# A change to a kernel

A Trainium2 kernel in raw Bass. Each change is traced through the code before it is run; then its result is given, and at the end why.

## The inputs

From the reference program:

~~~python
D_MODEL = 1024
BATCH = 1
SEQ = 512
DEPTH = 1
CHUNK = 64
POOL_WIDTH = D_MODEL // 2
POOL_GROUPS = 4
POOL_GROUP_DIM = POOL_WIDTH // POOL_GROUPS
POOL_WINDOWS = (2, 4, 8, 16)
CONV_WIDTH = D_MODEL // 2
CONV_K = 31
D_FF = 4 * D_MODEL
IN_COLS = POOL_WIDTH + 2 * CONV_WIDTH + 2 * D_MODEL
EPS = 1e-6
NSA_HEADS = 8
NSA_KV_GROUPS = 2
NSA_HPG = NSA_HEADS // NSA_KV_GROUPS
NSA_HEAD_DIM = 64
N_NSA_BRANCH = 3
CMP_LEN = 32
CMP_STRIDE = 16
CMP_HIDDEN = 128
SLC_LEN = 64
SLC_TOPK = 16
WINDOW = 512
Q_BLOCK = 128
FORCE_SCORE = 1.0e4
GLA_HEADS = 4
GLA_DK = 64
GLA_DV = 128
GLA_GATE_RANK = 16
GLA_GATE_TAU = 16.0
GLA_CHUNK = 64
ROPE_THETA = 500000.0
ROPE_DIM = NSA_HEAD_DIM // 4
D_FF_2 = (8 * D_MODEL + 3 * 256 - 1) // (3 * 256) * 256
NEG_INF = -1e30
NSA_Q_COLS = NSA_HEADS * NSA_HEAD_DIM
NSA_KV_COLS = N_NSA_BRANCH * 2 * NSA_KV_GROUPS * NSA_HEAD_DIM
NSA_GATE_COLS = NSA_HEADS * N_NSA_BRANCH
GLA_QK_COLS = GLA_HEADS * GLA_DK
GLA_V_COLS = GLA_HEADS * GLA_DV
def setup_inputs(seed=0):
    out = dict(first_inputs(seed))
    for name, value in second_inputs(seed + 1).items():
        if name != "x":
            out[name + "_2"] = value
    return out
def setup_inputs(seed=0):
    import zlib
    import numpy as np
    out = dict(_drawn_inputs(seed))
    spreads = {}
    factors = {'conv_b': 2.851,
     'conv_ln_b': 5.95,
     'norm_mix_2': 6.48,
     'cmp_pe_k_2': 8.0,
     'cmp_pe_v_2': 38.038,
     'cmp_k_w1_2': 3.97,
     'cmp_k_w2_2': 4.038,
     'gla_gate_b_2': 5.708,
     'gla_norm_2': 8.0,
     'norm_ffn_2': 17.057}
    for name, (base, spread) in spreads.items():
        noise = np.random.default_rng([zlib.crc32(name.encode()), seed]).standard_normal(out[name].shape)
        drawn = base * np.exp(spread * noise) if base else spread * noise
        out[name] = jnp.asarray(drawn.astype(out[name].dtype))
    for name, factor in factors.items():
        out[name] = (out[name] * factor).astype(out[name].dtype)
    return out
~~~

## The kernel

This version passes the check below. Parts that the changes do not touch are left out, as marked.

~~~python
import itertools
import numpy as np
import concourse.bass as bass
from concourse import mybir
from contextlib import ExitStack
P = 128
T = 512
D = 1024
KT = D // P
TT = T // P
POOL_G = 4
CONV_K = 31
# ... lines 13 to 77 left out
def build(nc, a, out):
# ... lines 79 to 81 left out
    def at(name, shape, dt, kb):
        return nc.alloc_sbuf_tensor_at(name, [P] + shape, dt, offset=16512 + int(kb * KB))
# ... lines 84 to 91 left out
    CB = 96
    IDENT = at("ident", [P], f32, CB)
# ... lines 94 to 103 left out
    SB = 105
    SQ = [at(f"sq{i}", [T], f32, SB + 2 * i) for i in range(2)]
    HS = [at(f"h_now{i}", [T], f32, SB + 4 + 2 * i) for i in range(2)]
    SQA, RS, RSTD = (at(n, [T], f32, SB + 8 + 2 * j) for j, n in enumerate(("sq_sum", "root", "rstd")))
    ROOTR, RSTDR = at("root_rows", [P], f32, SB + 10), at("rstd_rows", [P], f32, SB + 10.5)
# ... lines 109 to 126 left out
    SG = [at(f"glu_tanh{i}", [T], f32, SB + 4 + 2 * i) for i in range(2)]
# ... lines 128 to 132 left out
    MRAW = [at(f"mlp_raw{i}", [KT, SLAB], f32, kb) for i, kb in enumerate((64, R1 + 56, 48))]
    MLO = [at(f"mlp_lo{i}", [KT, SLAB], f32r, kb) for i, kb in enumerate((64, R1 + 56, 48))]
    MHI = [at(f"mlp_hi{i}", [KT, SLAB], f32r, kb) for i, kb in enumerate((72, 56))]
    MSUM = [at(f"mlp_sums{i}", [3, 4, P], f32, kb) for i, kb in enumerate((80, R1 + 82))]
    MSUML = [at(f"mlp_sums_lo{i}", [3, 4, P], f32r, kb) for i, kb in enumerate((80, R1 + 82))]
    MSUMH = [[at(f"mlp_sums_hi{i}", [2, 4, P], f32r, kb), at(f"mlp_last_sum_hi{i}", [1, 4, P], f32r, kb2)]
             for i, (kb, kb2) in enumerate(((86, 90), (SB + 8, R1 + 64)))]
# ... lines 140 to 143 left out
    RL = [at(f"relu{i}", [T], f32, SB + 4 + 2 * i) for i in range(2)]
    SMRAW, SMW = at("small_raw", [KT, P], f32, SB + 4), at("small_hi_and_lo", [KT, P], f32r, R1 + 82)
    PAIR32 = at("identity_pair", [32], f32, CB + 3.5)
    UHI, ULO = at("u_hi", [KT, T], f32r, R1), at("u_lo", [KT, T], f32r, R1 + 16)
    FF = [at(f"f_now{i}", [T], f32, SB + 2 * i) for i in range(2)]
    G = [nc.alloc_psum_tensor(f"gemm{i}", [P, T], f32) for i in range(4)]
    M = [nc.alloc_psum_tensor(f"misc{i}", [P, T], f32) for i in range(4)]
    ctx = ExitStack()
    sems = {}
    def S(name):
        if name not in sems:
            sems[name] = ctx.enter_context(nc.semaphore(name))
        return sems[name]
# ... lines 157 to 219 left out
    def lo_of(s):
        return EARLY_LO[EARLY[s]] if s in EARLY else MLO[(s - ML) % 3] if in_mlp(s) else WLO[SLOT[s]]
    def f_hi(t):
        return FHI[:, t % F_RING, :] if t < 5 * F_RING else FHI_END[:, t - 5 * F_RING, :]
    def f_lo(t):
        return FLO[:, t % F_RING, :] if t < 5 * F_RING else FLO_END[:, t - 5 * F_RING, :]
    UP_ORDER = (1, 6, 7, 5, 2, 4, 3)
    UP_JOINS = 9
    UP_U2, UP_U3, UP_U4, UP_C22, UP_C11, UP_C21, UP_RELU0, UP_C12, UP_RELU1 = range(1, 10)
    def up_done(u, p):
        return S("products"), 7 * (u - FIRST7) + UP_ORDER.index(p) + 1
    def up_joined(u, n):
        return S("joined"), UP_JOINS * (u - FIRST7) + n
    def up_copied(u):
        return S("copied"), u - FIRST7 + 1
    def up_bank(u, p):
        return M[(7 * (u - FIRST7) + UP_ORDER.index(p)) % 4]
    def up_read(u, p):
        return up_copied(u) if p == 1 else up_joined(u, {6: UP_U2, 7: UP_U3, 5: UP_C22, 2: UP_C11, 4: UP_C21, 3: UP_C12}[p])
    def up_part(sem, u, n):
        return S(sem), 3 * (u - FIRST7) + n
    def part(t, s):
        return t[:, 0:6, :] if s >= PH["fdown2"][0] else t[:]
    def col(name, j=0, h=False):
        return PV[:, ROW0[name] + j:ROW0[name] + j + 1]
    def tiles(ap):
        return ap.rearrange("(k p) c -> p k c", p=P)
    w_in, w_po, w_co, w_o = (tiles(a[n][0]) for n in ("w_in", "w_pool_out", "w_conv_out", "w_o"))
    w_up, w_down = tiles(a["w_up"][0]), tiles(a["w_down"][0])
    ds = bass.ds
    block = ctx.enter_context(nc.Block())
    CONST_DMAS = 7
    def small_groups(t, c0):
        return [t[:, :, 0:64].rearrange("p k (a x) -> p k a x", x=32)[:, :, :, c0:c0 + 16], t[:, :, 64 + 2 * c0:96 + 2 * c0]]
    ONEB, GTH, GATES = at("one", [1], f32, CB + 8), at("gate_tanh_small", [TT, 24], f32, CB + 8.125), at("gates", [TT, 24], f32, CB + 8.5)
    EL = at("gla_chunk_decay", [2, TT], f32, CB + 8.875)
    W1 = [at(f"cmp_w1_{i}", [16, P], f32, R1 + 8 * i) for i in range(2)]
    A = at("gla_attn", [GLA_H, T], f32, R1 + 16)
    OSB = at("gla_out", [GLA_H, T], f32, R1 + 16)
    RG = at("gla_gate", [GLA_H, T], f32, R1 + 24)
    QG, KG = at("q_gla", [2, T], f32, R1 + 32), at("k_gla", [2, T], f32, R1 + 36)
    VG = at("v_gla", [TT, GLA_H, GLA_DV], f32, R1 + 40)
    CUM, SMALL = at("log_decay", [2, T], f32, R1 + 48), at("lr_and_gates", [T], f32, R1 + 52)
    LEVM = at("level_masks", [LEVELS + 1, P], mybir.dt.uint8, R1 + 54)
    LEV32 = at("level_masks32", [LEVELS + 1, P], f32, R1 + 55)
    QL, KL = at("q_level", [2, T], f32, R1 + 55), at("k_level", [2, T], f32, R1 + 59)
    QLS, KLS = [at("q_level_even", [2, T], f32, R1), QL], [at("k_level_even", [2, T], f32, R1 + 4), KL]
    KG_TURNED = KLS[0][:, :, T // 2:T].rearrange("p j (r n) -> p j r n", n=P)
    RESET = at("chunk_start", [T], f32, R1 + 59)
    RS4 = at("gla_roots", [T], f32, R1 + 56)
    SQH = [SQ[0][:], SQ[1][:], KL[:, 0, :], KL[:, 1, :]]
    ONE32 = at("one_32nd", [P], f32, CB + 6.5)
    ST = at("gla_state", [2, 3, GLA_DV], f32, R1 + 63)
    KTOK = at("k_tokens", [TT, GLA_H * GLA_DK], f32, SB + 4)
    VS = [at(f"v_stage{i}", [T], f32, SB + 10 + 2 * i) for i in range(2)]
    QR, QT = at("q_raw", [4, T], f32, R1 + 66), at("q_rope", [4, T], f32, R1 + 32)
    KR, VT = at("k_rope", [2, T], f32, R1 + 74), at("v_tokens", [2, TT, P], f32, R1 + 78)
    RAWC = at("kv_cmp_raw", [2, T], f32, R1 + 82)
    RK = at("k_swapped", [2, T], f32, SB + 10)
    COS, SIN = at("cos", [T], f32, SB + 8), at("sin", [T], f32, R1 + 86)
    OBHI, OBLO = at("ob_hi", [4, T], f32r, R1 + 40), at("ob_lo", [4, T], f32r, R1 + 48)
    WINDOWS_DONE = (0 + 1 + 2 + 3) + (N_UP - FIRST7) + 3 + 16
    ZP = at("cmp_windows", [2, 16, 2 * 32], f32, R1 + 48)
    PES = at("cmp_positions_swapped", [2, 16], f32, R1 + 58)
    VBD = at("v_cmp_blocks", [2, 4 * HD], f32, R1 + 82)
    W2 = [at(f"cmp_w2_{i}", [HD], f32, CB + 6 + 0.25 * i) for i in range(2)]
    HT, HX = at("cmp_tanh", [P], f32, R1 + 64.5), at("cmp_hidden", [P], f32, R1 + 65)
# ... lines 287 to 293 stand in the diff
    FS = [at(f"o_factor{i}", [2], f32, R1 + 86.5 + 0.0625 * i) for i in range(2)]
    OAHI, OALO = at("oa_hi", [4, T], f32r, R1 + 66), at("oa_lo", [4, T], f32r, R1 + 56)
    AHI, ALO = at("ffn_in_hi", [8, 4, T // 2], f32r, R1), at("ffn_in_lo", [8, 4, T // 2], f32r, R1 + 32)
    ASUM = at("ffn_in_sums", [4, 4, T // 2], f32, R1 + 48)
    FRAW = [at(f"ffn_raw{i}", [KT, SLAB], f32, kb) for i, kb in enumerate((R1 + 64, 48, 64))]
    FLO_ = [at(f"ffn_lo{i}", [KT, SLAB], f32r, kb) for i, kb in enumerate((R1 + 64, 48, 64))]
    FHI_ = [at(f"ffn_hi{i}", [KT, SLAB], f32r, kb) for i, kb in enumerate((56, 72))]
    FSUM = [at(f"ffn_sums{i}", [3, 4, P], f32, kb) for i, kb in enumerate((R1 + 72, 80))]
    FSUML = [at(f"ffn_sums_lo{i}", [3, 4, P], f32r, kb) for i, kb in enumerate((R1 + 72, 80))]
    FSUMH = [at(f"ffn_sums_hi{i}", [3, 4, P], f32r, kb) for i, kb in enumerate((R1 + 78, 88))]
    XGN, FUP = at("x_gained_pair", [2, T], f32, R1 + 72), at("ffn_up", [2, T], f32, R1 + 84)
    FGATE = at("ffn_gate", [2, T], f32, SB + 4)
    JP1, JU2, JU3, JU4 = (at(n, [T // 2], f32, kb) for n, kb in (("copy_p1", 86), ("join_u2", 87), ("join_u3", 94), ("join_u4", 95)))
    ACTH, ACTL = at("ffn_act_hi", [KT, T], f32r, 16), at("ffn_act_lo", [KT, T], f32r, 32)
    OTK = at("out_tokens", [TT, D], f32, R1)
    XG = at("x_gained", [KT, T], f32, R1 + 16)
    ROOT_TOK, RSTD_TOK = at("out_root", [TT], f32, SB + 12), at("out_rstd", [TT], f32, SB + 12.5)
    SQE = at("end_squares", [2, T], f32, R1 + 82)
    END, HALF = PH["fdown_end"][2], T // 2
    GE = [G[(END + q) % 4] for q in range(4)]
    OUT_BANKS = [M[0], M[1], M[2], GE[0], GE[1], M[0], M[1], M[2]]
    OUT_AT = [1, 2, 3, 4, 5, 7, 6, 8]
    MEAN_BANKS = [M[3], GE[2]]
    X_BANKS = G + M[1:4] + [G[2]]
    X_ORDER = (2, 0, 1, 3, 4, 5, 6, 7)
    read = [S(f"misc_read{i}") for i in range(4)]
    STEPS = 8 * TT
    SCORE = [M[0:2], G[2:4]]
    PT_BANK = [(2, 2)] * (STEPS - 2) + [(2, 0)] * 2
    GATE_AHEAD, GATE_FIRST, GATE_LAST = 5, 17, 16
    SHARES = [0] + list(itertools.accumulate(2 if s and s % 8 == 0 else 1 for s in range(STEPS)))
    GATE_DONE = [GATE_FIRST + (8 * 24 - GATE_FIRST - GATE_LAST) * n // SHARES[-1] for n in SHARES]
    BLOCK_STEP = [next((n for n in range(STEPS) if GATE_DONE[n + 1] >= 24 * (bl + 1)), STEPS) for bl in range(8)]
    A_OUT_STEP = [n + 2 if n % 8 == 6 else n + 1 for n in BLOCK_STEP]
    H2, F2 = 7 * KT, 4 * KT
    SIDE = [slice(0, HALF), slice(HALF, T)]
    FFN_ROOT, FFN_RSTD = 5, 3
    SF, N_W = PH["fgate0"][0], 11
    W_SLAB = [PH[f"fgate{w}"][0] - SF for w in range(N_W)]
    SEVENS = [W_SLAB[w] + n for w in range(1, N_W) for n in range(2) if w + n != 2 or n == 0]
    GATE_N, UP_N = [[SEVENS.index(W_SLAB[w] + n) for w in range(2, N_W)] for n in range(2)]
    GATE_N, UP_N = [None, 0] + GATE_N, [None, None] + UP_N
    JOINS_TO = [sum(7 if x in UP_N else 8 for x in range(n)) for n in range(len(SEVENS))]
    SEVEN_OF = {f_: n for n, f_ in enumerate(SEVENS)}
    SPLIT_AT = [SF + sum(3 if x in SEVEN_OF else 1 for x in range(f_)) for f_ in range(N_SLABS - SF + 1)]
    TILE_HI_AT, SUMS_HI_AT = (5, 6, 7, 8, 10, 11, 13, 14), (9, 12, 15, 16)
    UP7 = N_UP - FIRST7
    PRODUCTS_0, JOINED_0, COPIED_0, SUMMED_0, PARTS_0, GAINED_0 = 7 * UP7, UP_JOINS * UP7, UP7, 3 * UP7, 4, KT
    PART_OF = {1: 1, 7: 1, 5: 2, 6: 2, 4: 2, 2: 3, 3: 3}
    LEFT_OF = {1: 0, 2: 2, 4: 3, 5: 4, 6: 5, 7: 6, 3: 7}
    ORDER = (1, 6, 7, 5, 2, 4, 3)
    U2_AT, U3_AT, U4_AT, C22_AT, C11_AT, C21_AT, C12_AT, SCALED_AT = range(1, 9)
    def done_at(n, p):
        return 7 * n + ORDER.index(p) + 1
    def joined_at(n, x):
        return S("joined"), JOINED_0 + JOINS_TO[n] + x
    def p_bank(n, p):
        return M[(done_at(n, p) - 1) % 4]
    def p_read(n, p):
        return (S("copied"), COPIED_0 + n + 1) if p == 1 else joined_at(n, {6: U2_AT, 7: U3_AT, 5: C22_AT, 2: C11_AT, 4: C21_AT, 3: C12_AT}[p])
    def sums_of(n):
        return FSUM[(n + 1) % 2], FSUMH[(n + 1) % 2], FSUML[(n + 1) % 2]
    def slab_done(f_):
        return (S("products"), PRODUCTS_0 + 7 * (SEVEN_OF[f_] + 1)) if f_ in SEVEN_OF else (S("block_full"), BLOCKS_BEFORE[SF + f_ + 1])
    ffn_raw_ready = [S("up_raw_ready1"), raw_ready[0], raw_ready[1]]
    def ffn_raw_full(f_):
        n = f_ % 3
        before = ring_pieces(n - 1, SF - 1) if n else 32 * (1 + len(range(1, N_ML, 3)))
# ... lines 362 to 513 left out
    def _(pe):
        def gemm(s, m, kts, col0, hi, lo, ready=None):
            pe.wait_ge(evac[m % 4], m // 4 + 1)
            bank, first = G[m % 4], True
            for n, kt in enumerate(kts):
                if ready:
                    ready(n)
                for w, x in ((hi_of, hi), (hi_of, lo), (lo_of, hi)):
                    last = n == len(kts) - 1 and w is lo_of
                    mm = nc.tensor.matmul(bank[:], w(s)[:, kt, col0:col0 + P], x(n), start=first, stop=last)
# ... lines 524 to 572 left out
        def mean_rows(src, start, stop, bank=M[0]):
            for j in range(TT):
                mm = nc.tensor.matmul(bank[32 * j:32 * j + 32, 0:P], INV[1024][:, 0:32], src[:, j * P:(j + 1) * P], start=start, stop=stop)
            return mm
        def spread_rstd(bank, n):
            pe.wait_ge(S("rows_inverted"), n)
            for j in range(TT):
                mm = nc.tensor.matmul(bank[:, j * P:(j + 1) * P], SEL[:, j:j + 1].broadcast_to([P, P]), RSTDR[:], start=True, stop=True)
# ... lines 581 to 655 left out
        def end_by_halves(name, hi, lo, q, first, last):
            s, m = PH[name][0] + 3, PH[name][2] + 6 + q % 2
            bank = G[m % 4] if q < 2 else M[q]
            if first == 0 and q < 2:
                pe.wait_ge(evac[m % 4], m // 4 + 1)
            for n in range(first, last):
                w, x = ((hi_of, hi), (hi_of, lo), (lo_of, hi))[n % 3]
                mm = nc.tensor.matmul(bank[:, 0:HALF], w(s)[:, n // 3, P * (q % 2):P * (q % 2) + P], x(n // 3)[:, SIDE[q // 2]],
# ... lines 664 to 674 left out
        def half_spread(half, bank):
            rows = slice(64 * half, 64 * half + 64)
            for j in range(2):
                mm = nc.tensor.matmul(bank[:, j * P:(j + 1) * P], SEL[rows, 2 * half + j:2 * half + j + 1].broadcast_to([64, P]),
# ... lines 679 to 744 left out
        def up_product(u, p):
# ... lines 746 to 752 left out
            for pair in range(4):
                (ah, al), (bh, bl) = left(p, pair), up_right(u, p, pair)
                for n, (w, x) in enumerate(((bh, ah), (bh, al), (bl, ah))):
                    mm = nc.tensor.matmul(up_bank(u, p)[:, 0:HALF], w, x, start=pair == 0 and n == 0, stop=pair == 3 and n == 2)
# ... lines 757 to 812 left out
        misc = [Count(x) for x in read]
        def take(b):
            if misc[b].n or misc[b].extra:
                misc[b].wait(pe)
            misc[b].n += 1
            return M[b]
# ... lines 819 to 862 left out
        b1 = take(1)
# ... lines 864 to 867 left out
        for j in range(2):
            rows = slice(32 * j, 32 * j + 32)
            nc.tensor.matmul(take(2 + j)[:], W2G[rows, j * P:(j + 1) * P], SMALL[rows, :], start=True, stop=True).then_inc(S("decay_in"), 1)
        gemm(s0 + 2, m0 + 4, range(KT), P, h(UHI), h(ULO))
        slab(s0 + 3, h(HHI), h(HLO), ready=h_ready(hlo))
        def to_tokens(src, bank, sem):
            for t in range(TT):
                mm = nc.tensor.transpose(bank[:, t * P:(t + 1) * P], src[:, t * P:(t + 1) * P], IDENT[:])
            mm.then_inc(S(sem), 1)
        def v_head(hd):
            pe.wait_ge(*evac_at(BLOCKS_BEFORE[s0 + 3] + hd))
            to_tokens(VS[hd % 2], take(hd), "v_T")
# ... lines 880 to 886 left out
        def level(l):
# ... lines 888 to 893 left out
            for j in range(2):
                banks = take(2 * j), take(2 * j + 1)
# ... lines 896 to 910 left out
        def v_branch(i):
            pe.wait_ge(*evac_at(BLOCKS_BEFORE[s0 + 7] + 3 + 2 * i))
            to_tokens(VS[i], take(0), "vb_T")
# ... lines 914 to 924 left out
        for j in range(2):
            to_tokens(KL[:, j, :], take(j), "k_T")
# ... lines 927 to 929 left out
        for j in range(2):
            bank = take(2 + j)
            for c in range(3):
                for q in range(2):
                    hd = 2 * j + q
                    mm = nc.tensor.matmul(bank[q * 64:q * 64 + 64, c * P:(c + 1) * P], KTOK[:, c, hd * 64:hd * 64 + 64],
# ... lines 936 to 941 left out
        for j in range(2):
            banks = take(2 * j), take(2 * j + 1)
# ... lines 944 to 956 left out
        for hd in range(GLA_H):
            pe.wait_ge(S("gla_sq_ready"), hd + 1)
            bank = take(0) if hd == 0 else bank
            nc.tensor.matmul(bank[32 * hd:32 * hd + 32, :], INV[128][:, 0:32], SQH[hd], start=True, stop=True).then_inc(S("gla_mean"), 1)
        gate_block(2)
        pe.wait_ge(S("gla_rstd"), 1)
        for hd in range(GLA_H):
            nc.tensor.matmul(take((hd + 1) % 4)[:], ONE32[32 * hd:32 * hd + 32, :], RS4[32 * hd:32 * hd + 32, :],
# ... lines 965 to 970 left out
        bank = take(2)
        for j in range(16):
            for kv in range(2):
                mm = nc.tensor.matmul(bank[64 * kv:64 * kv + 64, 0:P], ZP[:, kv, j, :], W1[kv][:, j, :], start=j == 0, stop=j == 15)
# ... lines 975 to 988 left out
        nc.tensor.transpose(take(3)[:, 0:P], HX[:], IDENT[:]).then_inc(S("hidden_T"), 1)
        gate_part(6, 0, 8)
        misc[3].wait(pe)
        bank = take(0)
        for g in range(2):
            mm = nc.tensor.matmul(bank[64 * g:64 * g + 64, 0:N_CMP], W2[0][:], HXT[:, g, 0:N_CMP], start=True, stop=True)
        mm.then_inc(S("cmp_full"), 1)
        bank = take(1)
        for g in range(2):
            mm = nc.tensor.matmul(bank[0:32, 64 * g:64 * g + 64], HXT[:, 2 + g, :], W2[1][:], start=True, stop=True)
        mm.then_inc(S("cmp_full"), 1)
        gate_part(6, 8, 12)
        misc[0].wait(pe)
        pe.wait_ge(S("masks_ready"), 1)
        banks = take(2), take(3)
        for g in range(2):
            nc.tensor.matmul(banks[g][:].rearrange("p (t h n) -> p t h n", h=4, n=32), IDENTB[:],
                             CMPMB[:].unsqueeze(2).broadcast_to([P, TT, 4, 32]), start=True, stop=False)
        for t in range(TT):
            for q in range(4):
                o = P * t + 32 * q
                for g in range(2):
                    mm = nc.tensor.matmul(banks[g][:, o:o + N_CMP], QR[64 * g:64 * g + 64, q, t * P:(t + 1) * P],
                                          KC[64 * g:64 * g + 64, 0:N_CMP], start=False, stop=t == TT - 1 and q == 3)
                    if t == TT - 1 and q == 3:
                        mm.then_inc(S("cmp_scores"), 1)
        gate_part(6, 12, 24)
        gate_block(7)
        pe.wait_ge(S("cmp_scaled"), 2)
        for t in range(TT):
            bank = take(t // 2) if t % 2 == 0 else bank
            for g in range(2):
                mm = nc.tensor.transpose(bank[:, (2 * (t % 2) + g) * P:(2 * (t % 2) + g + 1) * P],
                                         PC[:].rearrange("p t h n -> p t (h n)")[:, t, P * g:P * (g + 1)], IDENT[:])
            mm.then_inc(S("probs_T_full"), 1)
        sM, _, mM, _ = PH["merge_a"]
        def gate_matmuls(first, last):
            for x in range(first, last):
                bl, kt, n = x // 24, x % 24 // 3, x % 3
                m, s = mM + bl, sM + bl // 2
                if x % 48 == 0:
                    pe.wait_ge(S("lo_done"), s + 1)
                if x % 24 == 0:
                    if bl < 2:
                        for b in range(mM - 4, mM):
                            if b % 4 == bl:
                                pe.wait_ge(*evac_at(b))
                    else:
                        pe.wait_ge(*evac_at(m - 2))
                w, y = ((hi_of, HHI), (hi_of, HLO), (lo_of, HHI))[n]
                mm = nc.tensor.matmul(G[bl % 2][:], w(s)[:, kt, P * (bl % 2):P * (bl % 2) + P], y[:, kt, :],
                                      start=x % 24 == 0, stop=x % 24 == 23)
                if x % 24 == 23:
                    mm.then_inc(S("block_full"), 1)
        def scores(step):
            t, i, q = step // 8, step % 8 // 4, step % 4
            banks, w = SCORE[step % 2], t * P
            if step >= 2:
                pe.wait_ge(S("exp_done"), 2 * step - 2)
            for g in range(2):
                rows = slice(64 * g, 64 * g + 64)
                nc.tensor.matmul(banks[g][:, 0:w + P], QT[rows, q, w:w + P], KR[rows, i, 0:w + P],
                                 start=True, stop=True).then_inc(S("scores_full"), 1)
        def transpose_probs(step, g):
            t, q = step // 8, step % 4
            pe.wait_ge(S("probs_scaled"), 2 * step + g + 1)
            bank = take(PT_BANK[step][g])
# ... lines 1056 to 1061 stand in the diff
            else:
                take(3)
            for q in range(4):
                for g in range(2):
                    nc.tensor.matmul(M[3][HD * g:HD * g + HD, q * P:(q + 1) * P], VBD[:, g, HD * q:HD * q + HD],
                                     PCT[t // 2][:, 2 * (t % 2) + g, :], start=q == 0, stop=False)
        def values(step):
            t, i, q = step // 8, step % 8 // 4, step % 4
            misc[2].wait(pe)
            misc[0].wait(pe)
            for kb in range(t + 1):
                for g in range(2):
                    mm = nc.tensor.matmul(M[3][HD * g:HD * g + HD, q * P:(q + 1) * P], VT[:, i, kb, g * HD:g * HD + HD],
                                          PT[g][:, kb * P:(kb + 1) * P], start=False, stop=step % 8 == 7 and kb == t)
            mm.then_inc(S("pv_done"), 1)
        pe.wait_ge(S("ropes_ready"), 6)
        gate_matmuls(0, GATE_AHEAD)
        misc[0].wait(pe)
        misc[1].wait(pe)
        scores(0)
        for b in range(mM - 4, mM):
            if b % 4 >= 2:
                pe.wait_ge(*evac_at(b))
# ... lines 1085 to 1094 stand in the diff
            values(step)
        gate_matmuls(GATE_DONE[STEPS], 8 * 24)
        pe.wait_ge(S("oa_lo_ready"), TT)
        s0, _, b0, _ = PH["branch2"]
        for j in range(4):
            pe.wait_ge(S("lo_done"), s0 + j + 1)
            for b in range(4):
                if j == 0 and b in (1, 2):
                    pe.wait_ge(*evac_at(mM + 5 + b))
                hi, lo = ((OAHI, OALO), (OBHI, OBLO))[b % 2]
                gemm(s0 + j, b0 + 4 * j + b, range(4 * (b % 2), 4 * (b % 2) + 4), P * (b // 2), h(hi), h(lo))
        run("wout", h(HHI), h(HLO), ready=h_ready(H2 + KT))
        fbase = H2 + 2 * KT
        def right_of(t, tsum, p, pair):
            if p in (5, 6, 4):
                return tsum[:, (5, 6, 4).index(p), pair, :]
            c0 = P * (p in (7, 3))
            return t[:, 2 * pair + (p in (2, 3)), c0:c0 + P]
        def product(n, p):
            f_, (_, sums_hi, sums_lo) = SEVENS[n], sums_of(n)
            pe.wait_ge(S("lo_done"), SPLIT_AT[f_] + PART_OF[p])
            earlier = done_at(n, p) - 5
            if earlier >= 0:
                pe.wait_ge(*p_read(earlier // 7, ORDER[earlier % 7]))
            bank, a_ = p_bank(n, p), LEFT_OF[p]
            for pair in range(4):
                hi = right_of(FHI_[f_ % 2], sums_hi, p, pair)
                lo = right_of(FLO_[f_ % 3], sums_lo, p, pair)
                for i, (w_, x) in enumerate(((hi, AHI), (hi, ALO), (lo, AHI))):
                    mm = nc.tensor.matmul(bank[:, 0:HALF], w_, x[:, a_, pair, :], start=pair == 0 and i == 0,
                                          stop=pair == 3 and i == 2)
            mm.then_inc(S("products"), 1)
        def up_block(w, b, between=lambda k: None):
            f_, m = W_SLAB[w] + 1, PH[f"fup{w}"][2] + b
            if b == 0:
                pe.wait_ge(S("lo_done"), SPLIT_AT[f_] + 1)
            pe.wait_ge(evac[m % 4], m // 4 + 1)
            for k in range(KT):
                between(k)
                a_ = 2 * (k % 2)
                for n, (w_, x) in enumerate(((FHI_[f_ % 2], AHI), (FHI_[f_ % 2], ALO), (FLO_[f_ % 3], AHI))):
                    mm = nc.tensor.matmul(G[m % 4][:].rearrange("p (a n) -> p a n", n=HALF), w_[:, k, P * b:P * b + P],
                                          x[:, a_:a_ + 2, k // 2, :], start=k == 0 and n == 0, stop=k == KT - 1 and n == 2)
            mm.then_inc(S("block_full"), 1)
        def down_block(w, b):
            f_, m, c, j = PH[f"fpart{w}"][0] - SF, PH[f"fpart{w}"][2] + b, w // 2 - 1, w % 2
            if b == 0:
                pe.wait_ge(S("lo_done"), SPLIT_AT[f_] + 1)
            pe.wait_ge(evac[m % 4], m // 4 + 1)
            for k in range(4):
                if j == 0 and b == 0:
                    pe.wait_ge(S("hlo_ready"), fbase + 4 * c + k + 1)
                e = (4 * c + k) % KT
                for n, (w, x) in enumerate(((FHI_[f_ % 2], ACTH), (FHI_[f_ % 2], ACTL), (FLO_[f_ % 3], ACTH))):
                    mm = nc.tensor.matmul(G[m % 4][:], wide(w)[:, k, P * b:P * b + P], x[:, e, :],
                                          start=k == 0 and n == 0, stop=k == 3 and n == 2)
            mm.then_inc(S("block_full"), 1)
        def last_down(j, b, first, last):
            f_, m = PH["fdown2"][0] - SF + j, PH["fdown2"][2] + 2 * j + b
            if first == 0:
                pe.wait_ge(S("lo_done"), SPLIT_AT[f_] + 1)
                pe.wait_ge(evac[m % 4], m // 4 + 1)
            for n in range(first, last):
                k, (w, x) = n // 3, ((FHI_[f_ % 2], ACTH), (FHI_[f_ % 2], ACTL), (FLO_[f_ % 3], ACTH))[n % 3]
                if j == 0 and n % 3 == 0:
                    pe.wait_ge(S("hlo_ready"), fbase + 16 + k + 1)
# ... lines 1161 to 1165 left out
        def first_gate(b, k):
            m = PH["fgate0"][2] + b
            for n, (w_, x) in enumerate(((FHI_[0], AHI), (FHI_[0], ALO), (FLO_[0], AHI))):
                mm = nc.tensor.matmul(G[m % 4][:].rearrange("p (a n) -> p a n", n=HALF), w_[:, k, P * b:P * b + P], tile(x, k),
# ... lines 1170 to 1208 left out
        def end_block(q):
            half, b = q // 2, q % 2
            pe.wait_ge(evac[(END + q) % 4], (END + q) // 4 + 1)
            cols = slice(half * HALF, (half + 1) * HALF)
            for k in range(6):
                for n, (w, x) in enumerate(((FHI_[E_SLAB % 2], ACTH), (FHI_[E_SLAB % 2], ACTL), (FLO_[E_SLAB % 3], ACTH))):
                    mm = nc.tensor.matmul(GE[q][:, 0:HALF], w[:, k, P * b:P * b + P], x[:, k, cols],
# ... lines 1216 to 1223 left out
        def out_cols(t, ks):
            for k in ks:
                mm = nc.tensor.transpose(OUT_BANKS[2 * t + k // 4][:, (k % 4) * P:(k % 4 + 1) * P], XG[:, k, t * P:(t + 1) * P], IDENT[:])
# ... lines 1227 to 1259 left out
    def _(act):
# ... lines 1261 to 1404 left out
        def root_of_rows(n, root=None, bank=M[0]):
# ... lines 1406 to 1408 left out
            nc.scalar.activation(ROOTR[:], bank[:, 0:P], ACT.Sqrt, bias=EPSB[:]).then_inc(S("rows_rooted"), 1)
        def wo_right(b):
            act.wait_ge(S("right_full"), b + 1)
            act.wait_ge(S("sq_added"), KT)
            nc.scalar.activation(SQ[b][:, SIDE[1]], M[2 + b][:, 0:HALF], ACT.Square).then_inc(S("wo_squared"), 1)
            nc.scalar.activation(Y[:, 6 + b, SIDE[1]], M[2 + b][:, 0:HALF], ACT.Copy).then_inc(S("right_read"), 1)
# ... lines 1415 to 1472 left out
        def up_copy(u):
# ... lines 1474 to 1476 left out
            nc.scalar.activation(MP1[:], up_bank(u, 1)[:, 0:HALF], ACT.Copy).then_inc(S("copied"), 1)
# ... lines 1478 to 1590 left out
        A_(GTH[:], M[1][:, 0:TT * 32].rearrange("p (t n) -> p t n", n=32)[:, :, 0:24], ACT.Tanh, scale=0.5).then_inc(read[1], 1)
        split(4)
        for j in range(2):
            act.wait_ge(read[2 + j], 1)
# ... lines 1595 to 1607 left out
        def v_out(hd):
            act.wait_ge(S("v_T"), hd + 1)
            A_(VG[:, :, hd, :], M[hd][:].rearrange("p (c d) -> p c d", d=P), ACT.Copy).then_inc(read[hd], 1)
# ... lines 1611 to 1639 left out
        for k in range(7):
            for i in range(2):
                if k == 4 + 2 * i:
                    act.wait_ge(S("vb_T"), i + 1)
                    A_(VT[:, i, :, :], M[0][:].rearrange("p (c d) -> p c d", d=P), ACT.Copy).then_inc(read[0], 1)
# ... lines 1645 to 1668 left out
        for j in range(2):
            act.wait_ge(S("k_T"), j + 1)
            A_(KTOK[:, :, j * P:(j + 1) * P], M[j][:].rearrange("p (c d) -> p c d", d=P), ACT.Copy).then_inc(read[j], 1)
# ... lines 1672 to 1675 left out
        for hd in range(GLA_H):
            A_(OSB[:, hd, :], M[hd][:], ACT.Copy).then_inc(read[hd], 1)
        for hd in range(GLA_H):
            act.wait_ge(read[hd], (13, 12, 12, 12)[hd])
            A_(SQH[hd], OSB[:, hd, :], ACT.Square).then_inc(S("gla_sq_ready"), 1)
        act.wait_ge(S("gla_mean"), GLA_H)
        A_(RS4[:], M[0][:], ACT.Sqrt, bias=EPSB[:]).then_inc(read[0], 1)
# ... lines 1683 to 1692 left out
        A_(HXT[:].rearrange("p k n -> p (k n)"), M[3][:, 0:P], ACT.Copy).then_inc(read[3], 1)
# ... lines 1694 to 1697 left out
        for g in range(2):
            act.wait_ge(read[2 + g], 15)
            x = PC[:, :, 4 * g:4 * g + 4, :]
            A_(x, x, ACT.Exp).then_inc(S("cmp_probs"), 1)
        for p in range(2):
            act.wait_ge(S("probs_T_full"), 2 * (p + 1))
            A_(PCT[p][:], M[p][:].rearrange("p (c d) -> p c d", d=P), ACT.Copy).then_inc(read[p], 1)
# ... lines 1705 to 1710 left out
        def probs(step):
            t, q = step // 8, step % 4
            w = (t + 1) * P
            for g in range(2):
                act.wait_ge(S("neg_ready"), 2 * step + g + 1)
                if step >= 2:
                    act.wait_ge(S("probs_T_full"), 2 * step + 1 + g)
                A_(PB[q % 2][:, g, 0:w], SCORE[step % 2][g][:, 0:w], ACT.Exp, bias=NG[q % 2][:, g:g + 1],
                   accum_out=SUM[q % 2][:, g:g + 1]).then_inc(S("exp_done"), 1)
        def scale_probs(step):
            t, q = step // 8, step % 4
            act.wait_ge(S("factor_ready"), step + 1)
            for g in range(2):
                x = PB[q % 2][:, g, 0:(t + 1) * P]
                A_(x, x, ACT.Copy, scale=FS[q % 2][:, g:g + 1]).then_inc(S("probs_scaled"), 1)
# ... lines 1726 to 1731 left out
        for step in range(STEPS):
            if step + 1 < STEPS:
# ... lines 1734 to 1736 left out
            if step + 2 < STEPS:
# ... lines 1738 to 1746 left out
        for bl in range(8):
            if A_OUT_STEP[bl] >= STEPS:
# ... lines 1749 to 1792 left out
        for k in range(KT):
# ... lines 1794 to 1801 left out
            A_(AHI[:, 2 * (k % 2):2 * (k % 2) + 2, k // 2, :], XT[:, k, :].rearrange("p (a n) -> p a n", n=HALF), ACT.Copy,
# ... lines 1803 to 1820 left out
        def copy_p1(n):
# ... lines 1822 to 1824 left out
            A_(JP1[:], p_bank(n, 1)[:, 0:HALF], ACT.Copy).then_inc(S("copied"), 1)
# ... lines 1826 to 1878 left out
        def end_square(q):
            act.wait_ge(*evac_at(END + q))
            cols = slice(q // 2 * HALF, (q // 2 + 1) * HALF)
# ... lines 1882 to 1899 left out
    def _(dve):
        V = nc.vector
# ... lines 1902 to 1908 left out
        step = Count(S("vector_step"))
# ... lines 1910 to 1939 left out
        V.tensor_copy(IDENT[:], SETUP[:, 0, :]).then_inc(S("entry_made"), 1)
# ... lines 1941 to 1975 left out
        V.tensor_copy(IDENTB[:], IDENT[:])
        for r in (64, 96):
            V.tensor_copy(PAIR32[r:r + 32, :], IDENT[r:r + 32, r:r + 32])
# ... lines 1979 to 2124 left out
        def scaled_half(half, k, gain="norm_mix_post"):
            bank, sem = ((M[1], "y_left"), (M[2], "y_scaled"))[half]
            y = Y[:, k, SIDE[half]]
            V.scalar_tensor_tensor(y, y, col(gain, k), bank[:, 0:HALF], MUL, MUL).then_inc(S(sem), 1)
# ... lines 2129 to 2198 left out
        def up_join(u, p, dst, added):
            dve.wait_ge(*up_done(u, p))
            V.tensor_tensor(dst, added[:], up_bank(u, p)[:, 0:HALF], ADD).then_inc(S("joined"), 1)
# ... lines 2202 to 2298 left out
        def add_left(k):
            full(b0 + k)
            y = Y[:, k, SIDE[0]]
            V.tensor_tensor(y, y, G[(b0 + k) % 4][:, 0:HALF], ADD).then_inc(evac[(b0 + k) % 4], 1)
        def add_right(b):
            dve.wait_ge(S("right_full"), 3 + b)
            y = Y[:, 6 + b, SIDE[1]]
            V.tensor_tensor(y, y, M[2 + b][:, 0:HALF], ADD).then_inc(S("right_read"), 1)
# ... lines 2307 to 2354 left out
        dve.wait_ge(read[1], 1)
        V.tensor_scalar(GATES[:], GTH[:], 0.5, 0.5, MUL, ADD)
        dve.wait_ge(S("gpsimd_prepared"), 1)
        for j in range(2):
            dve.wait_ge(S("decay_in"), j + 1)
            V.tensor_scalar(QL[:, j, :], M[2 + j][:], col("gla_gate_b_2", j), None, ADD).then_inc(read[2 + j], 1)
# ... lines 2361 to 2392 left out
        def pick(l):
            for hd in range(GLA_H):
                dve.wait_ge(S("level_full"), 4 * l + hd + 1)
                if l < LEVELS:
# ... lines 2397 to 2399 left out
                    V.copy_predicated(late, mask, M[hd][:, 0:T // 2].rearrange("p (r b x) -> p r b x", r=2, x=h)).then_inc(read[hd], 1)
                else:
# ... lines 2402 to 2404 left out
                    ins.then_inc(read[hd], 1)
# ... lines 2406 to 2429 left out
        for j in range(2):
# ... lines 2431 to 2436 left out
            V.scalar_tensor_tensor(ST[:, j, 2, :], ST[:, j, 1, :], EL[:, j, 2:3], u[:, 2 * P:3 * P], MUL, ADD).then_inc(read[2 + j], 1)
# ... lines 2438 to 2445 left out
        dve.wait_ge(read[0], 14)
# ... lines 2447 to 2450 left out
        def gla_normed(hd):
            b = (hd + 1) % 4
            dve.wait_ge(S("late_full"), hd + 1)
            V.scalar_tensor_tensor(OSB[:, hd, :], OSB[:, hd, :], col("gla_norm_2"), M[b][:], MUL, MUL).then_inc(read[b], 1)
            dve.wait_ge(read[b], (15, 13, 13, 13)[b])
            V.tensor_tensor(OSB[:, hd, :], OSB[:, hd, :], RG[:, hd, :], MUL).then_inc(S("ob_ready"), 1)
        rope(0)
        gla_normed(0)
        split(14)
        gla_normed(1)
        rope(1)
        gla_normed(2)
        gla_normed(3)
        rope(2)
        rope(3)
        split(15)
        dve.wait_ge(S("branch_tanh"), GLA_H + 1)
        V.scalar_tensor_tensor(HX[:], HT[:], 1.0, M[2][:, 0:P], ADD, MUL).then_inc(read[2], 1)
        rope(4)
        rope(5)
        dve.wait_ge(S("cmp_full"), 1)
        V.tensor_scalar(KC[:, 0:N_CMP], M[0][:, 0:N_CMP], 0.5, None, MUL).then_inc(read[0], 1)
        dve.wait_ge(S("cmp_full"), 2)
        dve.wait_ge(S("gpsimd_prepared"), 6)
        for g in range(2):
            for q in range(4):
                ins = V.tensor_scalar(VBD[32 * q:32 * q + 32, g, HD * q:HD * q + HD], M[1][0:32, HD * g:HD * g + HD], 0.5, None, MUL)
        ins.then_inc(read[1], 1)
        for hd in range(GLA_H):
            dve.wait_ge(S("ob_hi_ready"), hd + 1)
            V.scalar_tensor_tensor(OBLO[:, hd, :], OSB[:, hd, :], 0.5, f(OBHI[:, hd, :]), MUL, SUB).then_inc(S("ob_lo_ready"), 1)
        for g in range(2):
            x = M[2 + g][:].rearrange("p (t h n) -> p t h n", h=4, n=32)
            mx = MXC[:, 16 * g:16 * g + 16].rearrange("p (t h) -> p t h", h=4)
            dve.wait_ge(S("cmp_scores"), g + 1)
            step.inc(V.reduce_max(mx, x, AX.X))
            step.wait(dve)
            step.inc(V.tensor_scalar(mx, mx, -1e29, None, MAX))
            step.wait(dve)
            V.tensor_tensor(PC[:, :, 4 * g:4 * g + 4, :], x, mx.unsqueeze(3).broadcast_to([P, TT, 4, 32]), SUB).then_inc(read[2 + g], 1)
        for g in range(2):
            sm = SMC[:, 16 * g:16 * g + 16].rearrange("p (t h) -> p t h", h=4)
            dve.wait_ge(S("cmp_probs"), g + 1)
            step.inc(V.reduce_sum(sm, PC[:, :, 4 * g:4 * g + 4, :], AX.X))
            step.wait(dve)
            step.inc(V.tensor_scalar(sm, sm, 1e-30, None, MAX))
            step.wait(dve)
            step.inc(V.reciprocal(sm, sm))
            step.wait(dve)
            step.inc(V.tensor_tensor(FC[:].rearrange("p (t h) -> p t h", h=HEADS)[:, :, 4 * g:4 * g + 4], sm,
                                     GATES[:, :, 12 * g:12 * g + 12:3], MUL))
        for g in range(2):
            x = PC[:, :, 4 * g:4 * g + 4, :]
            step.wait(dve, 1 - g)
            V.tensor_tensor(x, x, FC[:].rearrange("p (t h) -> p t h", h=HEADS)[:, :, 4 * g:4 * g + 4].unsqueeze(3).broadcast_to([P, TT, 4, 32]),
                            MUL).then_inc(S("cmp_scaled"), 1)
        split(16)
        def row_max(s):
            w = (s // 8 + 1) * P
            for g in range(2):
                dve.wait_ge(S("scores_full"), 2 * s + g + 1)
                diagonal = SCORE[s % 2][g][:, w - P:w]
                V.tensor_tensor(diagonal, diagonal, CAUS32[:], ADD).then_inc(S("masked"), 1)
            for g in range(2):
                dve.wait_ge(S("masked"), 2 * s + g + 1)
                V.reduce_max(NG[s % 2][:, g:g + 1], SCORE[s % 2][g][:, 0:w], AX.X, negate=True).then_inc(S("neg_ready"), 1)
        def probs_copy(s, g):
            w = (s // 8 + 1) * P
# ... lines 2519 to 2524 stand in the diff
            step.inc(V.reciprocal(FS[q % 2][:], SUM[q % 2][:]))
            step.wait(dve)
            V.tensor_tensor(FS[q % 2][:], FS[q % 2][:], GATES[:, t, 3 * q + 1 + i:24:12], MUL).then_inc(S("factor_ready"), 1)
        def oa_lo(t):
            dve.wait_ge(S("oa_hi_ready"), t + 1)
            cols = slice(t * P, (t + 1) * P)
            V.tensor_tensor(OALO[:, :, cols], M[3][:].rearrange("p (q n) -> p q n", n=P), f(OAHI[:, :, cols]), SUB).then_inc(S("oa_lo_ready"), 1)
        row_max(0)
# ... lines 2533 to 2544 stand in the diff
        dve.wait_ge(S("lo_done"), PH["branch2"][0] + 1)
        merge("branch2", 4 * KT, 0.5)
        def add_to_x(j, m, i):
            full(m, i, 4)
            x = XT[:, j + 4 * i, :]
            V.tensor_tensor(x, x, G[m % 4][:], ADD).then_inc(evac[m % 4], 1)
        def even_lo(f_):
            dve.wait_ge(S("hi_done"), SPLIT_AT[f_] + 1)
            V.tensor_tensor(upper(FLO_[f_ % 3], 0), upper(FRAW[f_ % 3], 0), f(upper(FHI_[f_ % 2], 0)), SUB).then_inc(S("lo_done"), 1)
        def sums_lo(f_):
            dve.wait_ge(S("hi_done"), SPLIT_AT[f_] + 2)
            sums, sums_h, sums_l = sums_of(SEVEN_OF[f_])
            V.tensor_tensor(sums_l[:], sums[:], f(sums_h[:]), SUB).then_inc(S("lo_done"), 1)
        def odd_lo(f_):
            dve.wait_ge(S("hi_done"), SPLIT_AT[f_] + 3)
            V.tensor_tensor(upper(FLO_[f_ % 3], 1), upper(FRAW[f_ % 3], 1), f(upper(FHI_[f_ % 2], 1)), SUB).then_inc(S("lo_done"), 1)
        def down_lo(f_):
            if f_ < N_SLABS - SF:
                dve.wait_ge(S("hi_done"), SPLIT_AT[f_] + 1)
                V.tensor_tensor(part(FLO_[f_ % 3], SF + f_), part(FRAW[f_ % 3], SF + f_), f(part(FHI_[f_ % 2], SF + f_)), SUB).then_inc(S("lo_done"), 1)
        X11, X12, X21, X22 = (XGN[:, b, SIDE[half]] for half in range(2) for b in range(2))
        def input_sums(pair):
            dve.wait_ge(S("x_gained"), GAINED_0 + 2 * pair + 2)
            s1, s2, s3, s4 = (ASUM[:, n, pair, :] for n in range(4))
            step.inc(V.tensor_tensor(s1, X21, X22, ADD))
            V.tensor_tensor(s3, X11, X21, SUB)
            step.wait(dve)
            step.inc(V.tensor_tensor(s2, s1, X11, SUB))
            step.wait(dve)
            V.tensor_tensor(s4, X12, s2, SUB).then_inc(S("ffn_in_part"), 1)
        def input_sums_lo(pair):
            dve.wait_ge(S("ffn_in_hi"), SUMS_HI_AT[pair])
            V.tensor_tensor(ALO[:, 4:8, pair, :], ASUM[:, :, pair, :], f(AHI[:, 4:8, pair, :]), SUB).then_inc(S("ffn_sums_split"), 1)
        def ffn_in_lo(k):
            dve.wait_ge(S("ffn_in_hi"), TILE_HI_AT[k])
            a_ = slice(2 * (k % 2), 2 * (k % 2) + 2)
            V.scalar_tensor_tensor(ALO[:, a_, k // 2, :], XT[:, k, :].rearrange("p (a n) -> p a n", n=HALF), col("norm_ffn_2", k),
                                   f(AHI[:, a_, k // 2, :]), MUL, SUB).then_inc(S("ffn_in_lo"), 1)
        s0, _, b0, _ = PH["wout"]
        for k in range(KT):
            if k:
                ffn_in_lo(k - 1)
            if k in (0, 2, 4):
                split_lo(s0 + k // 2 + 1)
            if k == 6:
                down_lo(0)
            if k == KT - 1:
                down_lo(1)
            add_to_x(k, b0 + k, 0)
            if k in (3, 5):
                input_sums((k - 3) // 2)
            if k in (4, 6):
                input_sums_lo((k - 4) // 2)
        ffn_in_lo(KT - 1)
        input_sums(2)
        invert_rows(FFN_ROOT)
        fbase = H2 + 2 * KT
        def join(n, p, out_, added):
            dve.wait_ge(S("products"), PRODUCTS_0 + done_at(n, p))
            V.tensor_tensor(out_, added, p_bank(n, p)[:, 0:HALF], ADD).then_inc(S("joined"), 1)
        def joined_into(n):
            return FUP if n in UP_N else FGATE
        def join_u2(n):
            dve.wait_ge(S("copied"), COPIED_0 + n + 1)
            join(n, 6, JU2[:], JP1[:])
        def join_u3(n):
# ... lines 2611 to 2724 left out
        def end_add(q):
            full(END + q)
            k, cols = 6 + q % 2, slice(q // 2 * HALF, (q // 2 + 1) * HALF)
            V.tensor_tensor(XT[:, k, cols], XT[:, k, cols], GE[q][:, 0:HALF], ADD).then_inc(evac[(END + q) % 4], 1)
# ... lines 2729 to 2743 left out
    def _(pool):
# ... lines 2745 to 2928 left out
        for b in range(2):
            pool.wait_ge(S("end_squared"), b + 1)
            pool.wait_ge(S("sq_added"), 4 * KT - 1 + b)
            Q.tensor_tensor(SQA[:, 0:HALF], SQA[:, 0:HALF], SQE[:, b, 0:HALF], ADD).then_inc(S("sq_added"), 1)
# ... lines 2933 to 2954 left out
~~~

## The check

Each version is built for the chip and then run in the instruction-level simulator with its race detector on. The run must end, and the outputs must be finite and agree with the reference within bounds. A version can fail by a data race, a semaphore race, a deadlock, NaN or inf, wrong values, a read of memory that it has not written, or a refusal by the build. The simulator fills memory that was never written with NaN and refuses most reads of bytes that still belong to an earlier tile. The race detector takes semaphore waits and drains, with what follows from them, as order. Queue order serves between TensorE's matmuls and transposes, except in the row-tile case below; on another engine it does not order a compute instruction's write after an earlier compute instruction's read, whatever the distance. It also counts as data races, when nothing orders them, two engines on one PSUM bank and 32-partition quadrant, reads included; two matmuls from different row tiles of one tiling mode into one bank and quadrant; and two Pool instructions in which different Q7 cores both read or both write the same 16 partitions, the cores being counted from each operand's start partition. A wait on an engine's compute instruction covers its earlier compute instructions. Most reads of SBUF or PSUM bytes last written under another tensor's name are refused, padding included.

## Change 1, to the kernel above

~~~diff
--- before.py
+++ after.py
@@ -287,7 +287,8 @@
     HXT, KC = at("cmp_hidden_T", [4, 32], f32, R1 + 65.5), at("k_cmp", [32], f32, R1 + 60)
     PC, PCT = at("p_cmp", [TT, HEADS, 32], f32, SB), [at(f"p_cmp_T{p}", [TT, P], f32, (R1 + 84, SB + 12)[p]) for p in range(2)]
     PB = [at(f"probs{i}", [2, T], f32, SB + 4 * i) for i in range(2)]
-    PT = [at(f"probs_T{i}", [T], f32, SB + 8 + 2 * i) for i in range(2)]
+    PT_PAIR = at("probs_T", [2, T], f32, SB + 8)
+    PT = [PT_PAIR[:, i, :] for i in range(2)]
     MXC, SMC, FC = (at(n, [TT * HEADS], f32, R1 + 86 + 0.125 * j) for j, n in enumerate(("cmp_max", "cmp_sum", "cmp_factor")))
     NG = [at(f"neg_max{i}", [2], f32, R1 + 86.625 + 0.0625 * i) for i in range(2)]
     SUM = [at(f"row_sum{i}", [2], f32, R1 + 86.75 + 0.0625 * i) for i in range(2)]
@@ -1056,6 +1057,14 @@
             for kb in range(t + 1):
                 mm = nc.tensor.transpose(bank[:, kb * P:(kb + 1) * P], PB[q % 2][:, g, kb * P:(kb + 1) * P], IDENT[:])
             mm.then_inc(S("probs_T_full"), 1)
+        def transpose_both(step):
+            t, q = step // 8, step % 4
+            pe.wait_ge(S("probs_scaled"), 2 * step + 2)
+            bank = take(PT_BANK[step][0])
+            for g in range(2):
+                for kb in range(t + 1):
+                    mm = nc.tensor.transpose(bank[:, g * HALF + kb * P:g * HALF + (kb + 1) * P], PB[q % 2][:, g, kb * P:(kb + 1) * P], IDENT[:])
+                mm.then_inc(S("probs_T_full"), 1)
         def cmp_values(t):
             if t:
                 pe.wait_ge(S("oa_lo_ready"), t)
@@ -1085,10 +1094,14 @@
         scores(1)
         gate_matmuls(GATE_AHEAD, GATE_DONE[0])
         for step in range(STEPS):
-            transpose_probs(step, 0)
-            if step + 2 < STEPS:
+            if step < 16:
                 scores(step + 2)
-            transpose_probs(step, 1)
+                transpose_both(step)
+            else:
+                transpose_probs(step, 0)
+                if step + 2 < STEPS:
+                    scores(step + 2)
+                transpose_probs(step, 1)
             gate_matmuls(GATE_DONE[step], GATE_DONE[step + 1])
             if step % 8 == 0:
                 cmp_values(step // 8)
@@ -2519,6 +2532,11 @@
             dve.wait_ge(S("probs_T_full"), 4 + 2 * s + g + 1)
             b = PT_BANK[s][g]
             V.tensor_copy(PT[g][:, 0:w], M[b][:, 0:w]).then_inc(read[b], 1)
+        def probs_copy_both(s):
+            w = (s // 8 + 1) * P
+            dve.wait_ge(S("probs_T_full"), 4 + 2 * s + 2)
+            b = PT_BANK[s][0]
+            V.tensor_copy(PT_PAIR[:, :, 0:w], M[b][:].rearrange("p (g n) -> p g n", n=HALF)[:, :, 0:w]).then_inc(read[b], 1)
         def factor(s):
             t, i, q = s // 8, s % 8 // 4, s % 4
             dve.wait_ge(S("exp_done"), 2 * s + 2)
@@ -2533,12 +2551,16 @@
         row_max(1)
         factor(0)
         for s in range(STEPS):
-            probs_copy(s, 0)
+            if s < 16:
+                probs_copy_both(s)
+            else:
+                probs_copy(s, 0)
             if s + 1 < STEPS:
                 factor(s + 1)
             if s and s % 8 == 0:
                 oa_lo(s // 8 - 1)
-            probs_copy(s, 1)
+            if s >= 16:
+                probs_copy(s, 1)
             if s + 2 < STEPS:
                 row_max(s + 2)
         oa_lo(TT - 1)
~~~

### Trace

1. Hunks in order.
   - Hunk 1: `probs_T0/1` become one tensor `probs_T`, [2, T] f32 at SB + 8. `PT[i]` is its view.
   - Hunk 2: adds `transpose_both`, which uses one `take` of the PT bank, columns `g * HALF + kb * P`, and two increments of `probs_T_full`.
   - Hunk 3: for steps 0 to 15 the PE loop issues `scores(step + 2)` and then `transpose_both(step)`. Later steps keep the old order.
   - Hunk 4: adds `probs_copy_both` on VectorE, with one read of M[2] and one increment of `read[2]`.
   - Hunk 5: for s < 16 both copies happen before `factor(s + 1)` and `oa_lo`.

2. Memory of hunk 1. [2, 512] f32 is 4096 bytes, so it covers SB+8 to SB+12, exactly the old pair. View i starts at SB+8+2i. PB ends at SB+8 and `PCT[1]` starts at SB+12, so nothing new overlaps. COS and RK lay in these bytes before. The first write is now `probs_copy_both(0)`, after `probs_T_full` 6. PE reached that transpose only after `pe.wait_ge(S("ropes_ready"), 6)`. The old write of `PT[1]` waited for the same value 6, and the intervening `factor(1)` waited only for exps and for its own reciprocal. The rope readers are ordered as far as the printed lines show. Every write and read of these bytes in the loop now goes under the name `probs_T`, steps 16 to 31 included. `PT[g][:, 0:w]` slices a two-dimensional view, which is legal.

3. Do two probability sets fit in one bank? Steps 0 to 7 have t = 0, so the columns are 0:128 and 256:384. Steps 8 to 15 have t = 1, giving 0:256 and 256:512. At step 15 the last write ends at column 512, the bank's 2 KiB. Step 16 would need 384 columns per g, and it takes the old branch. Each transpose overwrites its own columns. The Trainium skill's PSUM page says that a start flag clears only bits, not data, so the g = 1 transposes leave g = 0's columns intact. Nothing accumulates in M[2] here.

4. Operands of the copy. `M[b][:].rearrange("p (g n) -> p g n", n=HALF)[:, :, 0:w]` is [128, 2, w], and the destination `PT_PAIR[:, :, 0:w]` has the same shape. It is f32 from PSUM to SBUF on VectorE, with one PSUM input, so it is legal. For w = 128 only written columns are read. `PT_BANK[s][0]` is 2 for all s < 30, on both engines. `HALF` is defined before the engine bodies run.

5. Counts of `probs_T_full`. The compressed branch leaves 4. The increment stands inside `for g`, after the kb loop, so step s ends at 4 + 2s + 2. At s = 0 the copy waits for 6, at s = 8 for 22 and at s = 15 for 36. At s = 16 `probs_copy(16, 0)` waits for 37, which is the next increment. ACT's `probs(step)` waits for 2*step + 1 + g. For step 2 that is 5 and 6, the transposes of step 0, g = 0 and 1. PB is therefore overwritten only after its reader finished.

6. Counts of `read[2]`. One `take(2)` per step pairs with one `then_inc(read[b], 1)`. Step s+1's take waits for step s's copy, so no transpose writes M[2] while VectorE reads it. VectorE waits for both increments, so it never reads M[2] while g = 1 is still being written, which would otherwise be a bank collision. At the change of mode, step 16 takes after copy 15, then takes again after `probs_copy(16, 0)`. The total falls by 16. Would an absolute wait notice? The printed ones (12 to 15 on `read[...]`) all come before the attention loop. Later waits on `read[2]`, if any, are in left-out lines. The printed ones in PE go through `misc[2]`, which counts takes.

7. Is moving `scores(step + 2)` ahead safe? It waits for `exp_done` 2*step + 2. At step 0 it waits for 2 and overwrites M[0:2], whose exps are done and whose row maxima precede them through `neg_ready`. At step 1 it waits for 4 and writes G[2:4]. At step 15 it waits for 32 and writes G[2:4] for step 17. The old `transpose_probs(step, 0)` needed `probs_scaled`, which stands after these exps anyway, so no new dependency is added. Score indices run 0, 1 in the prologue, 2 to 17 in the new branch and 18 to 31 in the old one, each once. The row tiles of g = 0 and g = 1 keep separate banks.

8. Can the three queues block each other? At s = 0 VectorE has done `row_max(0)`, `row_max(1)` and `factor(0)`. The copy needs `probs_scaled` 2, from `scale_probs(0)`, which needs `factor_ready` 1: already given. PE's `scores(2)` needs exps of step 0 only. Then `factor(1)` needs `exp_done` 4, whose `neg_ready` came from `row_max(1)`. At s = 8 the copy needs the transposes of step 8. PE issues those before `cmp_values(1)`, which waits for `oa_lo_ready` 1, and VectorE issues `oa_lo(0)` after the copy. No cycle there. At s = 15 `row_max(17)` needs `scores(17)`, issued ahead of the transposes of 15. The ACT loop's exact order is left out. However, both scales of a step are issued together in `scale_probs`, so waiting for g = 1's transposes asks no further factor from VectorE than g = 0's did.

9. Write after read on PT. `probs_copy_both(s)` overwrites both halves, which `values(s - 1)` reads. PE issues `values(s - 1)` before the transposes of s. The Trainium skill's TensorE page says that matmuls complete in program order, so `probs_T_full` 4 + 2s + 2 covers them. In the other direction `values(step)` starts with `misc[2].wait(pe)`, which now means the single copy covering both g.

10. Does anything depend on the old place of `probs_copy(s, 1)` after `factor(s + 1)`? FS[(s+1)%2] is rewritten by `factor(s + 1)` while ACT's `scale_probs(s - 1)` read it. VectorE's wait on the transposes of s follows `probs_scaled` 2s + 2, which covers that scale. `SUM` and `NG` keep their waits (`exp_done`, `neg_ready`). M[3] is protected by `oa_lo_ready`, not by the copy.

11. Weighing. No printed line yields a race, a cycle or a foreign read. The riskiest new access is the paired VectorE read of M[2] after one take. It is closed by `dve.wait_ge(S("probs_T_full"), 4 + 2 * s + 2)` on one side and by the next `take` on the other. What remains is a hidden absolute count of `read[2]` after the loop, which would hang. The forecast is a pass.

Verdict before the run: it passes the check (chance of passing: 87 in 100).

### Result

The version passed the check. It also gave the right result on a Trainium2 chip.

## Why change 1 passed

A near version read memory that it had not written, or went out of bounds:

~~~text
RuntimeError: Attempt to read data for sbuf tensor probs_T0_201 (id: 157) accessed memory that's potentially conflicting with
  - probs_T_pair_203 (line 83, 
~~~

From that version to this one:

~~~diff
--- before.py
+++ after.py
@@ -288,6 +288,6 @@
     PC, PCT = at("p_cmp", [TT, HEADS, 32], f32, SB), [at(f"p_cmp_T{p}", [TT, P], f32, (R1 + 84, SB + 12)[p]) for p in range(2)]
     PB = [at(f"probs{i}", [2, T], f32, SB + 4 * i) for i in range(2)]
-    PT = [at(f"probs_T{i}", [T], f32, SB + 8 + 2 * i) for i in range(2)]
-    PT_PAIR = at("probs_T_pair", [2, T], f32, SB + 8)
+    PT_PAIR = at("probs_T", [2, T], f32, SB + 8)
+    PT = [PT_PAIR[:, i, :] for i in range(2)]
     MXC, SMC, FC = (at(n, [TT * HEADS], f32, R1 + 86 + 0.125 * j) for j, n in enumerate(("cmp_max", "cmp_sum", "cmp_factor")))
     NG = [at(f"neg_max{i}", [2], f32, R1 + 86.625 + 0.0625 * i) for i in range(2)]
~~~

The break was likeliest in the names of the four KiB at `SB + 8`. For steps 0 to 15 `probs_copy_both` writes them through `PT_PAIR`, while the untouched `values` reads `PT[g][:, kb * P:(kb + 1) * P]`. The line `PT = [PT_PAIR[:, i, :] for i in range(2)]` makes both reach one tensor, `probs_T`. The single copies from step 16 on use it too.

The near version kept `PT` as separate `probs_T{i}` allocations and put `probs_T_pair` over the same bytes. Its message names a read of `probs_T0` conflicting with `probs_T_pair`. That fits `values` reading `PT[0]` after the paired copy; the reading instruction is likely, as the message does not name it. The deciding rule is the check's: bytes last written under another tensor's name are refused. The near version's addresses are the same, so its fault looks like one of naming alone; its run on a chip is not shown.

The bank side holds as well. The two sets end at column 512 at step 15. The copy waits for `4 + 2 * s + 2`, after the last transpose of both g, and the next `take` waits for that copy. This keeps TensorE and VectorE apart on M[2], as the PSUM page requires.

The trace in hindsight. The forecast was right. Step 2 decided it: "Every write and read of these bytes in the loop now goes under the name `probs_T`" is what the near version broke. Steps 3, 5, 6 and 9 close the bank and the counts.

Step 6 has a false detail: "The printed ones (12 to 15 on `read[...]`)". The printed absolute waits also include value 1, in `act.wait_ge(read[2 + j], 1)` and `dve.wait_ge(read[1], 1)`. These too come before the attention loop, so the conclusion stands.

Step 6's doubt about later counts of `read[2]` and step 8's about the ACT loop rested on left-out lines. The pass settles both for the simulator, and the chip gave the right result. Step 2's rope readers were likewise partly unseen.

To carry over. When two buffers are merged so that one instruction can write both, check that every remaining reader and writer takes a view of the same allocation, because this check refuses bytes last written under another name even at equal addresses.
